# A change to a kernel

A Trainium2 kernel in Tile. Each change is traced through the code before it is run; then its result is given, and at the end why.

## The inputs

From the reference program:

~~~python
D_MODEL = 1024
BATCH = 1
SEQ = 512
DEPTH = 1
RET_HEADS = 4
RET_DK = 64
RET_DV = 128
RET_QK = RET_HEADS * RET_DK
RET_V = RET_HEADS * RET_DV
CHUNK = 128
FOX_HEADS = 8
FOX_DH = 64
FOX_W = FOX_HEADS * FOX_DH
Q_BLOCK = 128
D_FF = -(-8 * D_MODEL // (3 * 256)) * 256
ROPE_BASE = 10000.0
EPS = 1e-6
IN_SIZES = (RET_QK, RET_QK, RET_V, RET_V, FOX_W, FOX_W, FOX_W, FOX_HEADS, D_MODEL, D_MODEL)
IN_COLS = sum(IN_SIZES)
kernel_name = "hybrid_retention_fox_gated_block"
_drawn_inputs = setup_inputs
def setup_inputs(seed: int = 0) -> dict:
    key = jax.random.key(seed)
    ks = jax.random.split(key, 16)
    f32 = jnp.float32
    nrm = lambda k, shp: jax.random.normal(k, shp, f32)
    L = DEPTH
    return {
        "x": nrm(ks[0], (BATCH, SEQ, D_MODEL)),
        "g_mix": 1.0 + 0.02 * nrm(ks[1], (L, D_MODEL)),
        "w_in": nrm(ks[2], (L, D_MODEL, IN_COLS)) * D_MODEL ** -0.5,
        "b_forget": 1.0 + 0.5 * nrm(ks[3], (L, FOX_HEADS)),
        "g_ret_norm": 1.0 + 0.02 * nrm(ks[4], (L, RET_V)),
        "w_ret_o": nrm(ks[5], (L, RET_V, D_MODEL)) * RET_V ** -0.5,
        "g_fox_q": 1.0 + 0.02 * nrm(ks[6], (L, FOX_DH)),
        "g_fox_k": 1.0 + 0.02 * nrm(ks[7], (L, FOX_DH)),
        "w_fox_o": nrm(ks[8], (L, FOX_W, D_MODEL)) * FOX_W ** -0.5,
        "w_out": nrm(ks[9], (L, D_MODEL, D_MODEL)) * D_MODEL ** -0.5,
        "g_ffn": 1.0 + 0.02 * nrm(ks[10], (L, D_MODEL)),
        "w_gate": nrm(ks[11], (L, D_MODEL, D_FF)) * D_MODEL ** -0.5,
        "w_up": nrm(ks[12], (L, D_MODEL, D_FF)) * D_MODEL ** -0.5,
        "w_down": nrm(ks[13], (L, D_FF, D_MODEL)) * D_FF ** -0.5,
    }
def setup_inputs(seed=0):
    import zlib
    import numpy as np
    out = dict(_drawn_inputs(seed))
    spreads = {}
    factors = {'g_mix': 3.226, 'g_ret_norm': 8.0, 'g_fox_q': 8.0, 'g_fox_k': 8.0, 'g_ffn': 11.645}
    for name, (base, spread) in spreads.items():
        noise = np.random.default_rng([zlib.crc32(name.encode()), seed]).standard_normal(out[name].shape)
        drawn = base * np.exp(spread * noise) if base else spread * noise
        out[name] = __import__('jax').numpy.asarray(drawn.astype(out[name].dtype))
    for name, factor in factors.items():
        out[name] = (out[name] * factor).astype(out[name].dtype)
    return out
~~~

## The kernel

This version passes the check below. Parts that the changes do not touch are left out, as marked.

~~~python
from contextlib import ExitStack
import numpy as np
import concourse.bass as bass
import concourse.tile as tile
from concourse import mybir
from concourse._compat import with_exitstack
F32 = mybir.dt.float32
F32R = mybir.dt.float32r
I32 = mybir.dt.int32
BF16 = mybir.dt.bfloat16
AF = mybir.ActivationFunctionType
ALU = mybir.AluOpType
AX = mybir.AxisListType
P = 128
D = 1024
S = 512
NT = S // P
NK = D // P
RH, RDK, RDV = 4, 64, 128
FH, FD = 8, 64
# ... lines 21 to 26 left out
PAD_CST, PAD_FTOK, PAD_SM = 104, 104, 32
# ... lines 28 to 46 left out
def block_kernel(ctx: ExitStack, tc, x, xT, c_early, c_tab, c_late, w_qf, w_tok, w_vg, w_a, w_y, w_o, w_gu, w_gl, w_dn, w_dh, out):
    nc = tc.nc
    PS = bass.MemoryType.PSUM
    tt, ts, stt = nc.vector.tensor_tensor, nc.vector.tensor_scalar, nc.vector.scalar_tensor_tensor
    act = nc.scalar.activation
    pinned = [False, None]
    def after(ins, prev):
        tc.add_manual_dep(ins.ins, prev.ins.name, mybir.DependencyInfo(mybir.DependencyClass.NoSync, mybir.DependencyReason.DATA), reason="order")
    def in_order(ins):
        if pinned[0]:
            if pinned[1] is not None:
                after(ins, pinned[1])
            pinned[1] = ins
    def mm(o, **kw):
        in_order(nc.tensor.matmul(o, **kw))
    def turn(o, src):
        in_order(nc.tensor.transpose(out=o, in_=src, identity=ident))
    def f32(ap):
        return ap.bitcast(F32)
    cst = tc.alloc_tile_pool(name="cst", bufs=1, side="left")
    wp = tc.alloc_tile_pool(name="wp", bufs=1, side="left")
    ftok = tc.alloc_tile_pool(name="ftok", bufs=1, side="left")
    rtok = tc.alloc_tile_pool(name="rtok", bufs=1, side="left")
    drp = tc.alloc_tile_pool(name="drp", bufs=1, space=bass.MemoryType.DRAM)
    rwk = tc.alloc_tile_pool(name="rwk", bufs=2, side="left")
    sm = ctx.enter_context(tc.tile_pool(name="sm", bufs=2, side="right"))
    hp = tc.alloc_tile_pool(name="hp", bufs=1, side="right")
    bp = tc.alloc_tile_pool(name="bp", bufs=1, side="right")
    ps = tc.alloc_tile_pool(name="ps", bufs=2, space=PS)
    def bank(tag):
        return ps.tile([P, 512], F32, name=tag, tag=tag, bufs={"acc": 4, "sc": 2, "tp": 2}[tag])
    ce = cst.tile([P, C_EARLY], F32, name="ce")
    ss1 = cst.tile([P, NT], F32, name="ss1")
    rstd1 = cst.tile([P, NT], F32, name="rstd1")
    ones = cst.tile([P, P], F32, name="ones")
    gq = cst.tile([P, 1], F32, name="gq")
    r1 = cst.tile([P, S], F32, name="r1")
    cst.tile([P, PAD_CST], F32, name="pad")
    sm.tile([P, PAD_SM], F32, name="pad", tag="pad", bufs=1)
    warm = rwk.tile([P, 512], BF16, name="warm")
    nc.vector.memset(warm, 0.0)
    cold = sm.tile([P, 2], F32, name="cold", tag="cold", bufs=1)
    nc.gpsimd.memset(cold, 0.0)
    ctab = cst.tile([P, C_TAB], F32, name="ctab")
    ident, tri, mask = (ctab[:, o:o + P] for o in (T_ID, T_TRI, T_MASK))
    def rsqrt(dst, ss, inv_n, shape, nm, pool=None, behind=None):
        v = (pool or sm).tile(shape, F32, name=nm + "v", tag=nm + "v", bufs=1 if pool else 2)
        yi = (pool or sm).tile(shape, I32, name=nm + "y", tag=nm + "y", bufs=1 if pool else 2)
        a = (pool or sm).tile(shape, F32, name=nm + "a", tag=nm + "a", bufs=1 if pool else 2)
        y = yi.bitcast(F32)
        first = ts(out=v, in0=ss, scalar1=inv_n, scalar2=EPS, op0=ALU.mult, op1=ALU.add)
        if behind is not None:
            after(first, behind)
        ts(out=yi, in0=v.bitcast(I32), scalar1=1, scalar2=None, op0=ALU.logical_shift_right)
        ts(out=yi, in0=yi, scalar1=-1.0, scalar2=float(0x5F3759DF), op0=ALU.mult, op1=ALU.add)
        for i in range(3):
            stt(out=a, in0=y, scalar=-0.5, in1=y, op0=ALU.mult, op1=ALU.mult)
            tt(out=a, in0=a, in1=v, op=ALU.mult)
            last = stt(out=dst if i == 2 else y, in0=a, scalar=1.5, in1=y, op0=ALU.add, op1=ALU.mult)
        return last
# ... lines 107 to 115 stand in the diff
        turns[n] += 1
        return pool, pools.count(pool)
    def load_w(src, width=1024):
        pool, bufs = next_pool(raw_pools, 0)
        raw = pool.tile([P, WU if pool is wp else 1024], F32, name="raw", tag="raw", bufs=bufs)
        load_w.last = nc.sync.dma_start(out=raw[:, :width], in_=src)
        return raw
    def split_raw(raw, width=1024):
        pool, bufs = next_pool(part_pools, 1)
        h = pool.tile([P, WP if pool is wp else 1024], F32R, name="wh", tag="wh", bufs=bufs)
        l = pool.tile([P, WP if pool is wp else 1024], F32R, name="wl", tag="wl", bufs=bufs)
        split_raw.last = (nc.scalar.copy(out=h[:, :width], in_=raw[:, :width]),
                          tt(out=l[:, :width], in0=raw[:, :width], in1=f32(h)[:, :width], op=ALU.subtract))
        return h, l
    def split_w(src, width=1024):
        h, l = split_raw(begun.pop(0) if begun else load_w(src, width), width)
        if coming:
            begun.append(load_w(*coming.pop(0)))
        return h, l
    begun, coming = [], []
    def gmix(k):
        return ce[:, C_GMIX + k:C_GMIX + k + 1]
    def gffn(k):
        return ce[:, C_GFFN + k:C_GFFN + k + 1]
    def three(o, sh, sl, mh, ml, first, last):
        mm(o, lhsT=sh, rhs=mh, start=first, stop=False)
        mm(o, lhsT=sh, rhs=ml, start=False, stop=False)
        mm(o, lhsT=sl, rhs=mh, start=False, stop=last)
    def split_ps(src, h, l):
        nc.scalar.copy(out=h, in_=src)
        tt(out=l, in0=src, in1=f32(h), op=ALU.subtract)
    xh = hp.tile([P, NK, S], F32R, name="xh")
    xl = hp.tile([P, NK, S], F32R, name="xl")
    xf = [rtok.tile([P, 4, S], F32, name="xf", tag=f"rtok{i}") for i in range(2)]
    xs = [ftok.tile([P, 2, D], F32, name="xs", tag=n) for n in ("qf", "kf")]
    raws = [wp.tile([P, WU], F32, name="raw", tag="raw", bufs=RAW) for u in range(2)]
    spare = ftok.tile([P, 2, 1024], F32, name="spare", tag="vf")
    raws += [spare[:, u, :] for u in range(2)]
    first_units = [[wp.tile([P, WP], F32R, name=n, tag=n, bufs=WB) for n in ("wh", "wl")] for u in range(4)]
    for k in range(NK):
        u, cs = k // 2, slice(k % 2 * 512, k % 2 * 512 + 512)
        raw, xk, (h, l) = raws[u][:, cs], xf[k // 4][:, k % 4, :], first_units[u]
        load = nc.sync.dma_start(out=xk, in_=xT[:, k, :])
        if k == 0:
            nc.scalar.dma_start(out=ce, in_=c_early)
            nc.scalar.copy(out=cold[:, 0:1], in_=cold[:, 1:2])
# ... lines 162 to 165 left out
        act(out=xh[:, k, :], in_=xk, func=AF.Copy, scale=gmix(k))
        first = nc.vector.tensor_copy(out=h[:, cs], in_=raw)
        low = stt(out=xl[:, k, :], in0=xk, scalar=gmix(k), in1=f32(xh)[:, k, :], op0=ALU.mult, op1=ALU.subtract)
        if k == 0:
            after(low, first)
            head = first
        tt(out=l[:, cs], in0=raw, in1=f32(h)[:, cs], op=ALU.subtract)
    accs = [bank(("sc", "tp")[t // 2]) for t in range(NT)]
    pinned[0] = True
    for k in range(NK):
# ... lines 176 to 178 left out
        if k < 2:
            for n, (a, b) in enumerate(((xh, h), (xl, h), (xh, l))):
                for t in range(NT):
                    mm(accs[t], lhsT=a[:, k, tqs[t]], rhs=b[:, cs], start=k + n == 0, stop=False)
# ... lines 183 to 196 left out
    for k in range(NK):
        xk = xf[k // 4][:, k % 4, :]
        act(out=xk, in_=xk, func=AF.Copy, scale=gmix(k))
# ... lines 200 to 203 left out
    nc.gpsimd.tensor_scalar_mul(gq, ce[:, C_GQ:C_GQ + 1], FD ** -0.5)
    gk = ce[:, C_GK:C_GK + 1]
    def broadcast_cols(r, dst, wide=None, behind=None):
        pb = bank("tp")
        if wide is not None:
            one = nc.vector.tensor_copy(out=wide, in_=r.rearrange("p (t o) -> p t o", o=1).broadcast_to([P, NT, P]))
            if behind is not None:
                after(one, behind)
        for t in range(NT):
            if wide is None:
                rb = sm.tile([P, P], F32, name="rb", tag="rb")
                ts(out=rb, in0=ones, scalar1=r[:, t:t + 1], scalar2=None, op0=ALU.mult)
            turn(pb[:, t * P:(t + 1) * P], rb if wide is None else wide[:, t, :])
        nc.scalar.copy(out=dst, in_=pb)
    def tok_group(src, evac, cuts=(512,), done=(), behind=None):
        u = 0
        for c, w in enumerate(cuts):
            accs = [bank("acc") for _ in range(NT)]
            kpu = 1024 // (w // 256 * 256)
            for k in range(NK):
                if k % kpu == 0:
                    h, l = done[u] if u < len(done) else split_w(src(u, w * kpu), w * kpu)
                    if behind is not None and u == len(done):
                        after(split_raw.last[0], behind)
# ... lines 228 to 238 left out
    class Fill:
        def __init__(self, *gens):
            self.gens, self.debt = list(gens), 0.0
        def step(self):
# ... lines 243 to 248 left out
        def __call__(self, us):
            self.debt += us
            while self.debt > 0:
                c = self.step()
# ... lines 253 to 256 left out
        def until(self, left):
            while len(self.gens) > left:
                self.step()
    def evac_to(dst, func):
        def f(t, c, acc):
            act(out=dst[:, t, :], in_=acc, func=func, scale=rstd1[:, t:t + 1])
# ... lines 263 to 268 left out
    HS = S // 2
    A11, A12, A21, A22 = ((0, 0), (1, 0), (0, HS), (1, HS))
    sums = ftok.tile([P, 2, 4, HS], F32, name="sums", tag="vf")
    def x_sum(n, p, q, op, behind=None):
        for i in range(2):
            to = sums[:, n, 2 * i:2 * i + 2, :]
            p_, q_ = (to if b is None else xv[i][:, :, b[0], b[1]:b[1] + HS] for b in (p, q))
            one = tt(out=to, in0=p_, in1=q_, op=op)
            if behind is not None:
                after(one, behind)
# ... lines 279 to 282 left out
    def split_to_parts(src, h, l):
        nc.scalar.copy(out=h, in_=src)
        tt(out=l, in0=src, in1=f32(h), op=ALU.subtract)
    def x_block(b):
        return lambda j, tp: tuple(f[:, 2 * j + b[0], b[1] + tp * P:b[1] + (tp + 1) * P] for f in (xh, xl))
    def halves_of(block, add=None, behind=None):
        parts = []
        for v in range(2):
            if add is not None:
                one = tt(out=block[:, v, :], in0=block[:, v, :], in1=add[:, v, :], op=ALU.add)
                if behind is not None:
                    after(one, behind)
            parts.append(split_raw(block[:, v, :]))
        return parts
    def products(os, parts, stat, new, by_bank=False):
        steps = [(j, tp) for j in range(4) for tp in range(2)]
        for j, tp in sorted(steps, key=lambda s: s[1]) if by_bank else steps:
# ... lines 300 to 302 left out
            for n, (a, b) in enumerate(((sh, h), (sl, h), (sh, l))):
                mm(os[tp], lhsT=a, rhs=b[:, cs], start=new and j + n == 0, stop=j == 3 and n == 2, skip_group_check=not new)
    def squares(t, behind):
        junk = ftok.tile([P, D], BF16, name="junk", tag="sq", bufs=1)
        one = act(out=junk, in_=xs[t // 2][:, t % 2, :], func=AF.Square, accum_out=ss1[:, t:t + 1])
        after(one, behind)
        return one
    def add_to(block, v, other, behind=None):
        one = tt(out=block[:, v, :], in0=block[:, v, :], in1=other[:, v, :], op=ALU.add)
        if behind is not None:
            after(one, behind)
    z_ = [bank("acc") for _ in range(2)]
    x_ = [bank("acc") for _ in range(2)]
# ... lines 316 to 318 left out
    sq = squares(1, squares(0, split_raw.last[0]))
    b11_low = split_raw.last[1]
# ... lines 321 to 323 left out
    after(split_raw.last[0], sq)
    sq = squares(3, squares(2, split_raw.last[0]))
    t1.append(split_raw(B11[:, 1, :]))
    after(split_raw.last[0], sq)
    t1_low = split_raw.last[1]
    us = [ftok.tile([P, 4, 512], F32, name="u", tag=n) for n in ("qf", "kf")]
    for tp in range(2):
        nc.scalar.copy(out=us[tp][:, 0, :], in_=x_[tp])
# ... lines 332 to 334 left out
    def queue(ins):
        after(ins, turn_of[0])
        turn_of[0] = ins
        return ins
    def half(block, v):
        parts = split_raw(block[:, v, :])
        queue(split_raw.last[1])
        return parts
    def sum_half(block, v, other):
        queue(tt(out=block[:, v, :], in0=block[:, v, :], in1=other[:, v, :], op=ALU.add))
    def x_parts(n, p, q, op):
        for i in range(2):
            to = sums[:, n, 2 * i:2 * i + 2, :]
            p_, q_ = (to if b is None else xv[i][:, :, b[0], b[1]:b[1] + HS] for b in (p, q))
            queue(tt(out=to, in0=p_, in1=q_, op=op))
    def x_low(n):
        h = bp.tile([P, 4, HS], F32R, name="sh", tag="sh", bufs=2)
        l = bp.tile([P, 4, HS], F32R, name="sl", tag="sl", bufs=2)
        nc.scalar.copy(out=h, in_=sums[:, n])
        queue(tt(out=l, in0=sums[:, n], in1=f32(h), op=ALU.subtract))
# ... lines 355 to 358 left out
    b3_cast = split_raw.last[0]
    products(x_, b3, s2, False)
    turn_of[0] = rsqrt(rstd1, ss1, 1.0 / D, [P, NT], "n1", behind=turn_of[0])
    for tp in range(2):
        after(nc.scalar.copy(out=us[tp][:, 3, :], in_=z_[tp]), b3_cast)
    for t in range(NT):
        evac_to(rz, AF.Copy)(t, 0, accs[t])
    for tp in range(2):
        nc.scalar.copy(out=us[tp][:, 1, :], in_=x_[tp])
# ... lines 368 to 370 left out
    y_ = [bank("sc") for _ in range(2)]
# ... lines 372 to 379 left out
    for tp in range(2):
        nc.scalar.copy(out=us[tp][:, 2, :], in_=x_[tp])
# ... lines 382 to 385 left out
    wide = ftok.tile([P, NT, P], F32, name="wide", tag="sq", bufs=1)
# ... lines 387 to 392 left out
    for tp in range(2):
        queue(tt(out=vr[:, tp, :], in0=y_[tp], in1=us[tp][:, 0, :], op=ALU.add))
    queue_q = split_raw(load_w(w_qf[0, :, :1024]))
    queue(split_raw.last[1])
    turn_act = [split_raw.last[0]]
    def act_queue(ins):
        after(ins, turn_act[0])
        turn_act[0] = ins
    def scaled(o, bank_, t):
        act_queue(act(out=o, in_=bank_, func=AF.Copy, scale=rstd1[:, t:t + 1]))
    def gate_of(t):
        act_queue(act(out=gs[:, t, :], in_=gs[:, t, :], func=AF.Silu, scale=rstd1[:, t:t + 1]))
    products(x_, b7, x_block(A22), False, by_bank=True)
    for tp in range(2):
        queue(tt(out=gs[:, tp, :], in0=z_[tp], in1=us[tp][:, 1, :], op=ALU.subtract))
    for tp in range(2):
        queue(tt(out=gs[:, tp + 2, :], in0=us[tp][:, 3, :], in1=us[tp][:, 2, :], op=ALU.subtract))
    for tp in range(2):
# ... lines 411 to 420 left out
    orh = orp.tile([P, RH, S], F32R, name="orh")
    orl = orp.tile([P, RH, S], F32R, name="orl")
# ... lines 423 to 429 left out
    fox = {}
    def ret_rotate(t):
        z5 = rz[:, t, :].rearrange("p (a h s d) -> p a h s d", a=2, h=RH, s=2)
        z1, z2 = z5[:, :, :, 0, :], z5[:, :, :, 1, :]
        c = cosv[:, t].broadcast_to([P, 2, RH, 32])
        s = sinv[:, t].broadcast_to([P, 2, RH, 32])
# ... lines 436 to 439 left out
        first = gp.tensor_tensor(out=ta, in0=z1, in1=c, op=ALU.mult)
        if t == 0:
            tc.add_manual_dep(first.ins, last_low.ins.name, mybir.DependencyInfo(mybir.DependencyClass.Sync, mybir.DependencyReason.DATA), reason="GpSimd's part comes behind most of the sums")
        gp.tensor_tensor(out=tb, in0=z2, in1=s, op=ALU.mult)
# ... lines 444 to 446 left out
        gp.tensor_tensor(out=tcc, in0=z1, in1=s, op=ALU.mult)
        gp.tensor_tensor(out=td, in0=z2, in1=c, op=ALU.mult)
        gp.tensor_tensor(out=r5[:, :, :, 1, :], in0=tcc, in1=td, op=ALU.add)
        kz = rwk.tile([P, 256], F32, name="kz", tag="kz")
        last = gp.tensor_tensor(out=kz.rearrange("p (h d) -> p h d", h=RH), in0=rot[:, 256:512].rearrange("p (h d) -> p h d", h=RH),
                         in1=ce[:, C_ZETA:C_ZETA + RH].rearrange("p (h o) -> p h o", o=1).broadcast_to([P, RH, RDK]), op=ALU.mult)
        ret[t].update(rot=rot, kz=kz, rotated=last)
    def ret_turn(t):
        rot = ret[t]["rot"]
        rT = rwk.tile([P, 6, P], F32, name="rT", tag="rT")
        pt = bank("tp")
        for j in range(4):
            turn(pt[:, j * P:(j + 1) * P], rot[:, j * P:(j + 1) * P])
        nc.scalar.copy(out=rT[:, 0:4, :], in_=pt.rearrange("p (j q) -> p j q", j=4))
        tt(out=rT[:, 4:6, :], in0=rT[:, 0:2, :], in1=xiT, op=ALU.mult)
        ret[t].update(rT=rT)
    def ret_scores(t):
        rT, kz = ret[t]["rT"], ret[t]["kz"]
        sT = rwk.tile([P, 512], F32, name="sT", tag="sT")
        sps = [bank("tp") for e in range(2)]
        for e, sp in enumerate(sps):
            rows = slice(e * 64, (e + 1) * 64)
            for a in range(2):
                mm(sp[:, a * P:(a + 1) * P], lhsT=rT[rows, 2 + a, :], rhs=rT[rows, a, :], start=True, stop=True)
            tt(out=sT[:, e * 256:(e + 1) * 256], in0=sp[:, 0:256], in1=dec[:, e * 256:(e + 1) * 256], op=ALU.mult)
        ret[t].update(sT=sT)
        if t < NT - 1:
            kv = (ret[t - 1]["o"][0] if t else bank("sc"))[:, 256:512]
            for h in range(RH):
                rows = slice((h % 2) * 64, (h % 2 + 1) * 64)
                mm(kv[rows, (h // 2) * P:(h // 2 + 1) * P], lhsT=kz[:, h * RDK:(h + 1) * RDK], rhs=vr[:, t, h * P:(h + 1) * P], start=True, stop=True)
# ... lines 478 to 480 left out
            else:
                st = ret[t]["st"]
                for a in range(2):
                    stt(out=sn[:, a, :], in0=st[:, a, :], scalar=ce[:, C_GCH + a:C_GCH + a + 1], in1=kv[:, a * P:(a + 1) * P], op0=ALU.mult, op1=ALU.add)
            ret[t + 1].update(st=sn)
    def ret_values(t):
        rT, sT = ret[t]["rT"], ret[t]["sT"]
        o = [bank("sc") for e in range(2)]
        pairs = [(e, a, slice(a * P, (a + 1) * P)) for e in range(2) for a in range(2)]
        for e, a, os in pairs:
            h = 2 * a + e
            mm(o[e][:, os], lhsT=sT[:, (2 * e + a) * P:(2 * e + a + 1) * P], rhs=vr[:, t, h * P:(h + 1) * P], start=t == 0 or a == 0, stop=t == 0, skip_group_check=t > 0)
        if t:
            for e, a, os in pairs:
                rows = slice(e * 64, (e + 1) * 64)
                mm(o[e][:, os], lhsT=rT[rows, 4 + a, :], rhs=ret[t]["st"][rows, a, :], start=False, stop=True, skip_group_check=True)
        ret[t].update(o=o)
    def ret_norm(t):
        o = ret[t]["o"]
        o = [o[h % 2][:, (h // 2) * P:(h // 2 + 1) * P] for h in range(RH)]
        mv = sm.tile([P, RH, 2], F32, name="mv", tag="mv")
        bs = sm.tile([P, RH, 6], F32, name="bs", tag="bs")
        r4 = sm.tile([P, RH], F32, name="r4", tag="r4")
        for h in range(RH):
            first = nc.vector.bn_stats(out=bs[:, h, :], in_=o[h])
            if "fz" in fox:
                after(first, fox["fz"])
# ... lines 508 to 510 left out
        for h in range(RH):
            hs = slice(h * P, (h + 1) * P)
            ts(out=og[:, hs], in0=o[h], scalar1=mv[:, h, 0:1], scalar2=r4[:, h:h + 1], op0=ALU.subtract, op1=ALU.mult)
        ret[t].update(og=og)
    def ret_out(t):
        og = ret[t]["og"]
        after(gp.tensor_tensor(out=gs[:, t, :], in0=gs[:, t, :], in1=gret, op=ALU.mult), ret[1]["rotated"])
        tt(out=og, in0=og, in1=gs[:, t, :], op=ALU.mult)
        pt = bank("tp")
        for h in range(RH):
            turn(pt[:, h * P:(h + 1) * P], og[:, h * P:(h + 1) * P])
        tq = slice(t * P, (t + 1) * P)
        split_ps(pt.rearrange("p (h q) -> p h q", h=RH), orh[:, :, tq], orl[:, :, tq])
    vf = ftok.tile([P, NT, FH * FD], F32, name="vf", tag="vf")
    qf = ftok.tile([P, NT, FH * FD], F32, name="qf", tag="qf")
    kf = ftok.tile([P, NT, FH * FD], F32, name="kf", tag="kf")
    fz = ftok.tile([P, NT, FH], F32, name="fz")
    def head_norm(z):
        s8 = sm.tile([P, NT, FH], F32, name="s8", tag="s8")
        def one(t):
            sq = ftok.tile([P, 512], F32, name="sq", tag="sq", bufs=1)
            act(out=sq, in_=z[:, t, :], func=AF.Square)
            nc.vector.tensor_reduce(out=s8[:, t, :], in_=sq.rearrange("p (h d) -> p h d", h=FH), axis=AX.X, op=ALU.add)
            if t == NT - 1:
                r8 = sm.tile([P, NT, FH], F32, name="r8", tag="r8")
                rsqrt(r8.rearrange("p t h -> p (t h)"), s8.rearrange("p t h -> p (t h)"), 1.0 / FD, [P, NT * FH], "n8")
                for u in range(NT):
                    z3 = z[:, u, :].rearrange("p (h d) -> p h d", h=FH)
                    gp.tensor_tensor(out=z3, in0=z3, in1=r8[:, u, :].rearrange("p (h o) -> p h o", o=1).broadcast_to([P, FH, FD]), op=ALU.mult)
                normed.append(z)
        return one
    normed = []
    qnorm, knorm = head_norm(qf), head_norm(kf)
    def evac_qf(t, c, acc):
        sc = rstd1[:, t:t + 1]
        act(out=qf[:, t, c * 256:c * 256 + 256], in_=acc[:, 0:256], func=AF.Copy, scale=sc)
        if c:
            fox["fz"] = stt(out=fz[:, t, :], in0=acc[:, 256:264], scalar=sc, in1=ce[:, C_BF:C_BF + FH], op0=ALU.mult, op1=ALU.add)
            qnorm(t)
    def evac_kf(t, c, acc):
        act(out=kf[:, t, :], in_=acc, func=AF.Copy, scale=rstd1[:, t:t + 1])
        knorm(t)
    def fox_bias(h):
        cb = fwk.tile([P, S], F32, name="cb", tag="cb", bufs=CBUF)
# ... lines 555 to 560 stand in the diff
        for t in ts_:
            nc.vector.transpose(out=turn_heads.sq.rearrange("p b a t j -> p a b t j")[:, :, :, t, :], in_=z[:, t, :].rearrange("p (a b j) -> p a b j", a=4, b=4))
    def put_heads(z, sq, name):
        zd = drp.tile([4, 32, 4, 512], F32, name="zd", tag="zd" + name)
        zt = z.rearrange("p t f -> p (t f)").rearrange("p (u c j) -> p u c j", c=4, j=32)
        for c in range(4):
            put = nc.sync.dma_start(out=zd[:, :, c, :].rearrange("b j x -> j b x"), in_=sq[32 * c:32 * c + 32].rearrange("p b a t j -> p b (a t j)"))
            after(put, load_w.last)
        for c in range(4):
            nc.sync.dma_start(out=zt[:, :, c, :], in_=zd[:, :, c, :].rearrange("b j (u i) -> (b j) u i", i=32))
    def turn_q():
        if normed and "rotated" in ret[NT - 1]:
            if "q" not in fox:
                turn_heads(qf)
            elif fox["q"] == 2:
                put_heads(qf, turn_heads.sq, "q")
            fox["q"] = fox.get("q", 0) + 1
    def fox_prep(a, e, part):
        r, o = ((ra, rb), (rb, ra))[e]
        z, g = ((kf, gk), (qf, gq))[part]
        zr, gr = z[r, a, :], g[r]
        h = fwk.tile([P, S], F32R, name=("tk", "tq")[part], tag=f"{('tk', 'tq')[part]}{e}", bufs=1)
        act(out=h[r], in_=zr, func=AF.Copy, scale=gr)
        if part == 0:
            nc.sync.dma_start(out=f32(h)[o], in_=f32(h)[r])
        to = h[o] if part else kls[e][r]
        stt(out=to, in0=zr, scalar=gr, in1=f32(h)[r], op0=ALU.mult, op1=ALU.subtract)
        fox[("k", "q")[part], e] = h
    def fox_scores(a, e, i):
# ... lines 590 to 633 stand in the diff
            if k % 4 == 0:
                h, l = split_w(src(k // 4))
            for m2 in range(2):
                fs = slice(k % 4 * 256 + m2 * P, k % 4 * 256 + m2 * P + P)
                three(accs[m2], h[:, fs], l[:, fs], mh[:, k, :], ml[:, k, :], k == 0, k == 4 * nu - 1)
                if k == 4 * nu - 1:
                    evac(m2, accs[m2])
                yield S * MM3
    sig = {}
    def gates(mp, which=(0, 1)):
        for g in which:
            def evac(m2, acc):
                sg = sgp.tile([P, S], F32, name="sg", tag="sg", bufs=SG)
                tt(out=sg, in0=acc, in1=r1, op=ALU.mult)
                sig[g, 2 * mp + m2] = sg
            yield from feat(lambda u: w_a[g, mp, u], 2, xh, xl, evac)
    pinned[0] = True
    fill = Fill(tok_group(lambda u, width: w_qf[u, :, :width], evac_qf, (256, 264), (queue_q,), turn_act[0]),
                tok_group(unit(1), evac_kf), tok_group(unit(0), evac_to(vf, AF.Copy)), gates(0), gates(1), gates(2), gates(3, (0,)))
    coming += [(w_qf[u, :, :w * 4], w * 4) for u, w in ((1, 256), (2, 264), (3, 264))] + [(w_tok[g, u], 1024) for g in (1, 0) for u in range(4)]
    begun += [load_w(*coming.pop(0)) for _ in range(2)]
    ret_rotate(0)
    fill(RF[0])
    broadcast_cols(rstd1, r1, wide, turn_of[0])
    ret_turn(0)
    ret_rotate(1)
    fill(RF[1])
    ret_scores(0)
    for t in range(NT):
        fill(RF[2])
        if t + 1 < NT:
            ret_turn(t + 1)
            if t + 2 < NT:
                ret_rotate(t + 2)
        if t:
            fill(RF[3])
            ret_out(t - 1)
        turn_q()
        fill(RF[3])
        turn_q()
# ... lines 674 to 677 left out
    fill(RF[4])
# ... lines 679 to 681 left out
    fill.until(5)
    turn_q()
    turn_heads(kf, range(2, NT))
    fzf = fz.rearrange("p t h -> p (t h)")
    fa = ftok.tile([P, NT * FH], F32, name="fa")
    lf = ftok.tile([P, NT, FH], F32, name="lf")
    lff = lf.rearrange("p t h -> p (t h)")
    stt(out=fa, in0=fzf, scalar=-1.0, in1=fzf, op0=ALU.mult, op1=ALU.max)
    act(out=fa, in_=fa, func=AF.Exp, scale=-1.0)
    act(out=fa, in_=fa, func=AF.Ln, bias=1.0)
    stt(out=lff, in0=fzf, scalar=0.0, in1=fa, op0=ALU.min, op1=ALU.subtract)
    lp = ftok.tile([P, NT - 1, FH], F32, name="lp")
    nc.vector.tensor_copy(out=lp[:, 0, :], in_=lf[:, 0, :])
    for j in range(1, NT - 1):
        tt(out=lp[:, j, :], in0=lp[:, j - 1, :], in1=lf[:, j, :], op=ALU.add)
    fill(CF[0])
    cps = bank("tp")
    mm(cps[:, :NT * FH], lhsT=tri, rhs=lff, start=True, stop=False)
    mm(cps[:, FH:NT * FH], lhsT=ones, rhs=lp.rearrange("p t h -> p (t h)"), start=False, stop=True)
    cs = ftok.tile([P, NT, FH], F32, name="cs")
    ftok.tile([P, PAD_FTOK], F32, name="pad")
    nc.vector.tensor_copy(out=cs, in_=cps[:, 0:NT * FH].rearrange("p (t h) -> p t h", t=NT))
    put_heads(kf, turn_heads.sq, "k")
    rwk.release()
    rtok.release()
    fill(CF[1])
    pc = bank("tp")
    for t in range(NT):
        turn(pc[0:FH, t * P:(t + 1) * P], cs[:, t, :])
    cT = ftok.tile([FH, S], F32, name="cT", tag="sq", bufs=1)
    nc.vector.tensor_scalar_mul(cT, pc[0:FH, :], -1.0)
    cd = drp.tile([FH, S], F32, name="cd")
    nc.sync.dma_start(out=cd, in_=cT)
    fwk = tc.alloc_tile_pool(name="fwk", bufs=2, side="left")
    ofp = tc.alloc_tile_pool(name="ofp", bufs=1, side="right")
    kls = [fwk.tile([P, S], F32R, name="kl", tag=f"kl{e}", bufs=1) for e in range(2)]
    for e, o in enumerate((rb, ra)):
        gp.memset(f32(kls[e])[o], 0.0)
    fill(CF[2])
    for part in range(2):
        fox_prep(0, 0, part)
    fill(CF[3])
    fill(PF)
# ... lines 725 to 746 stand in the diff
    ftok.release()
    mgp = tc.alloc_tile_pool(name="mgp", bufs=1, side="left")
    mgh = mgp.tile([P, NK, S], F32R, name="mgh")
    mgl = mgp.tile([P, NK, S], F32R, name="mgl")
    for mp in range(4):
        if mp > 0:
            fill.until(3 - mp)
            if mp == 3:
                run(gates(mp, (1,)))
        ys = []
        for g, (yh, yl) in enumerate(((orh, orl), (ofh, ofl))):
            run(feat(lambda u: w_y[g, mp], 1, yh, yl, lambda m2, acc: ys.append(acc)))
        for m2 in range(2):
            m = 2 * mp + m2
            s0, s1 = sig[0, m], sig[1, m]
            for sg in (s0, s1):
                after(act(out=sg, in_=sg, func=AF.Sigmoid), fox["last"])
            tt(out=s0, in0=ys[m2], in1=s0, op=ALU.mult)
            tt(out=s1, in0=ys[2 + m2], in1=s1, op=ALU.mult)
            tt(out=s0, in0=s0, in1=s1, op=ALU.add)
            nc.scalar.copy(out=mgh[:, m, :], in_=s0)
            tt(out=mgl[:, m, :], in0=s0, in1=f32(mgh)[:, m, :], op=ALU.subtract)
    ofp.release()
    sgp.release()
    orp.release()
    hp.release()
    HT = S // 2
    xp = tc.alloc_tile_pool(name="xp", bufs=1, side="right")
    x1 = xp.tile([P, NK, S], F32, name="x1")
    xfh = [xp.tile([P, 7, HT], F32R, name="xfh", tag=f"xfh{j}") for j in range(4)]
    xfl = [xp.tile([P, 7, HT], F32R, name="xfl", tag=f"xfl{j}") for j in range(4)]
    s4 = xp.tile([P, 4, HT], F32, name="s4", tag="s4")
    wq = tc.alloc_tile_pool(name="wq", bufs=1, side="right")
    tmp = tc.alloc_tile_pool(name="tmp", bufs=1, side="left")
    sqs = r1
    A11, A21, A12, A22, S1, S2, S3 = range(7)
    S4 = A21
    for i in range(4):
        nc.sync.dma_start(out=x1[:, 2 * i:2 * i + 2, :], in_=xT[:, 2 * i:2 * i + 2, :])
    def split_x(j, at, f):
        cast = nc.scalar.copy(out=xfh[j][:, at, :], in_=f)
        tt(out=xfl[j][:, at, :], in0=f, in1=f32(xfh[j])[:, at, :], op=ALU.subtract)
        return cast
    def x_sums(j):
        fx = tmp.tile([P, 7, HT], F32, name="fx", tag="fx")
        for m2 in range(2):
            act(out=fx[:, 2 * m2:2 * m2 + 2, :], in_=x1[:, 2 * j + m2, :].rearrange("p (s t) -> p s t", s=2), func=AF.Copy, scale=gffn(2 * j + m2))
        tt(out=fx[:, S1, :], in0=fx[:, A21, :], in1=fx[:, A22, :], op=ALU.subtract)
        tt(out=fx[:, S2, :], in0=fx[:, S1, :], in1=fx[:, A11, :], op=ALU.subtract)
        tt(out=fx[:, S3, :], in0=fx[:, A11, :], in1=fx[:, A21, :], op=ALU.subtract)
        tt(out=s4[:, j, :], in0=fx[:, S2, :], in1=fx[:, A12, :], op=ALU.add)
        split_x(j, slice(S1, S3 + 1), fx[:, S1:S3 + 1, :])
    for mp in range(4):
        def evac_o(m2, acc):
# ... lines 801 to 804 left out
            act(out=hi, in_=xn, func=AF.Copy, scale=gffn(m))
            stt(out=lo, in0=xn, scalar=gffn(m), in1=f32(hi), op0=ALU.mult, op1=ALU.subtract)
            if m == 0:
                act(out=sqs, in_=xn, func=AF.Square)
            else:
                sq2 = tmp.tile([P, S], F32, name="sq2", tag="sq2")
                act(out=sq2, in_=xn, func=AF.Square)
                gp.tensor_tensor(out=sqs, in0=sqs, in1=sq2, op=ALU.add)
        for n, _ in enumerate(feat(lambda u: w_o[mp, u], 2, mgh, mgl, evac_o)):
# ... lines 814 to 832 left out
    def part(raw, pinned_=True):
        w2 = raw.shape[-1]
        h, l = (f[:, :w2] for f in ring_parts())
        part.cast = nc.scalar.copy(out=h, in_=raw)
# ... lines 837 to 843 left out
        queue(tt(out=raws[g][b][v], in0=raws[g][b][v], in1=raws[g][c][v], op=ALU.add))
# ... lines 845 to 847 left out
    def gu(os, parts, slot, new, w, by=1):
        steps = [(j, tp) for j in range(4) for tp in range(2)]
        for j, tp in sorted(steps, key=lambda s: (s[0] // by, s[1], s[0])):
# ... lines 851 to 853 left out
            for n, (a, b) in enumerate(((sh, h), (sl, h), (sh, l))):
                mm(os[tp][:, :w], lhsT=a, rhs=b[:, cs], start=new and j + n == 0, stop=j == 3 and n == 2, skip_group_check=not new)
# ... lines 856 to 859 left out
    def prepare(k):
# ... lines 861 to 866 left out
        cast = nc.scalar.copy(out=h, in_=raw)
        if n > 0:
            after(cast, prepare.last)
        tt(out=l, in0=raw, in1=f32(h), op=ALU.subtract)
        if n % 4 == 2:
            prepare.hl = wq.tile([P, 4, S], F32R, name="hl", tag="b2")
        hl = (xp.tile([P, 2, S], F32R, name="hl", tag="s4") if n % 4 == 0 else fq.tile([P, 2, S], F32R, name="hl", tag="b2f") if n % 4 == 1
              else prepare.hl[:, 2 * (n % 4) - 4:2 * (n % 4) - 2, :])
        ph, pl = (hl[:, i, :].rearrange("p (s t) -> p s t", s=2) for i in range(2))
        prepare.last = nc.scalar.copy(out=ph, in_=h_tile(k))
        if n > 0:
            after(prepare.last, cast)
        prepare.low = tt(out=pl, in0=h_tile(k), in1=f32(ph), op=ALU.subtract)
        parts_of[k] = (h, l, hl[:, 0, :], hl[:, 1, :])
    def p_sums(j):
        fx = wq.tile([P, 4, HT], F32, name="fx", tag="b1")
        a11, a21, a12, a22 = (pf[:, s2, 2 * j + m2, :] for m2 in range(2) for s2 in range(2))
        after(tt(out=fx[:, 0, :], in0=a21, in1=a22, op=ALU.subtract), prepare.low)
        tt(out=fx[:, 1, :], in0=fx[:, 0, :], in1=a11, op=ALU.subtract)
        tt(out=fx[:, 2, :], in0=a11, in1=a21, op=ALU.subtract)
        tt(out=fx[:, 3, :], in0=fx[:, 1, :], in1=a12, op=ALU.add)
        after(split_x(j, A11, a11), prepare.last)
# ... lines 889 to 906 left out
    def put_h(g, cs):
        for c in cs:
            pb = bank("tp")
            for t in range(NT):
                turn(pb[:, t * P:(t + 1) * P], hs[g][t][:, c * P:(c + 1) * P])
            nc.scalar.copy(out=h_tile(4 * g + c), in_=pb.rearrange("p (s t) -> p s t", s=2))
    SQUARES = range(5)
    def turn_squares(g, t, pinned_=True):
        to = squares[g, t // 2].rearrange("p b c t j -> p c b t j")[:, :, :, t % 2, :]
        turned = nc.vector.transpose(out=to, in_=hs[g][t].rearrange("p (c b j) -> p c b j", c=4, b=4))
# ... lines 917 to 919 left out
    def put_squares(g, half, which=range(16)):
        for i in which:
            a, b = i // 4, i % 4
            to = pf[32 * b:32 * b + 32, half, 4 * g:4 * g + 4, :].rearrange("p c (t a j) -> p (c t) a j", t=2, a=4)
            nc.sync.dma_start(out=to[:, :, a, :], in_=squares[g, half][32 * a:32 * a + 32, b].rearrange("p c t j -> p (c t) j"))
# ... lines 925 to 927 left out
    for g, w in enumerate(GROUPS):
# ... lines 929 to 932 left out
        x_, z_, y_ = [bank("acc") for _ in range(2)], [bank("acc") for _ in range(2)], [bank("sc") for _ in range(2)]
        def keep(slot, os, behind=None):
            for tp in range(2):
                copy = nc.scalar.copy(out=u_(tp, slot), in_=os[tp][:, :w])
                if behind:
                    after(copy, behind)
# ... lines 939 to 961 left out
        if g == 0:
            pb = bank("tp")
            for t in range(NT):
                mm(pb[:, t:t + 1], lhsT=sqs[:, t * P:(t + 1) * P], rhs=ones[:, 0:1], start=True, stop=True)
# ... lines 966 to 971 left out
        def gate_0():
            for tp in range(2):
                queue(tt(out=u_(tp, 0), in0=y_[tp][:, :w], in1=u_(tp, 0), op=ALU.add))
                act(out=u_(tp, 0), in_=u_(tp, 0), func=AF.Silu, scale=rstd2[:, tp:tp + 1])
# ... lines 976 to 1007 left out
        for tp in range(2):
# ... lines 1009 to 1012 left out
        for tp in range(2):
            queue(tt(out=u_(tp, 1), in0=z_[tp][:, :w], in1=u_(tp, 1), op=ALU.subtract))
        for tp in range(2):
            queue(stt(out=u_(tp, 0), in0=u_(tp, 1), scalar=rstd2[:, tp:tp + 1], in1=u_(tp, 0), op0=ALU.mult, op1=ALU.mult))
# ... lines 1017 to 1020 left out
        for tp in range(2):
            act(out=u_(tp, 2), in_=x_[tp][:, :w], func=AF.Silu, scale=rstd2[:, tp + 2:tp + 3])
            queue(stt(out=u_(tp, 2), in0=u_(tp, 3), scalar=rstd2[:, tp + 2:tp + 3], in1=u_(tp, 2), op0=ALU.mult, op1=ALU.mult))
# ... lines 1024 to 1027 left out
    accs = [bank(("sc", "acc", "acc", "tp")[b // 2]) for b in range(8)]
# ... lines 1029 to 1043 left out
    for k in range(HALF + 2, NF):
        prepare(k)
        if k - HALF - 2 in (0, 2):
# ... lines 1047 to 1049 left out
            for t in range(2):
                after(turn_squares(SQUARES[-1], 2 * half + t, False), prepare.low)
# ... lines 1052 to 1068 left out
    def split_to(src, tags):
# ... lines 1070 to 1074 left out
        split_to.last = nc.scalar.copy(out=h, in_=src), tt(out=l, in0=src, in1=f32(h), op=ALU.subtract)
        return h, l
    def factors(src, behind=None):
        raw, t = wtile("raw"), wtile("t")
        t13, t24 = t[:, 0:2, :], t[:, 2:4, :]
        nc.sync.dma_start(out=raw, in_=src)
        blocks = raw[:, 1:4, :]
        a = split_to(blocks, ("ah", "al"))
        tt(out=t13, in0=raw[:, 1:4:2, :], in1=raw[:, 0:1, :].broadcast_to([P, 2, 512]), op=ALU.add)
        factors.cast, c0 = split_to.last[0], split_to(t13, ("c0",))
        factors.casts = factors.cast, split_to.last[0]
        if behind:
            after(split_to.last[0], behind[0])
        tt(out=t24[:, 0, :], in0=t13[:, 0, :], in1=blocks[:, 2, :], op=ALU.add)
        tt(out=t24[:, 1, :], in0=t24[:, 0, :], in1=blocks[:, 1, :], op=ALU.add)
        c1 = split_to(t24, ("c1",))
        return {"B11": (a, 0), "B21": (a, 1), "B22": (a, 2), "T1": (c0, 0), "T3": (c0, 1), "T2": (c1, 0), "T4": (c1, 1)}
    def product(o, w, slot, new, js=range(4)):
        (h, l), i = w
        for j in js:
            fs = slice(j * P, (j + 1) * P)
            for n, (st, mv) in enumerate(((h, xfh), (h, xfl), (l, xfh))):
                first = new and j == 0 and n == 0
                mm(o, lhsT=st[:, i, fs], rhs=mv[j][:, slot, :], start=first, stop=j == 3 and n == 2, skip_group_check=not new)
    def half_products(w, q, casts=None):
        x, y, z = (bank(t)[:, 0:HT] for t in ("sc", "acc", "acc"))
# ... lines 1101 to 1103 left out
        nc.scalar.copy(out=u[:, 0, :], in_=x)
        product(x, w["T2"], S2, False)
        half_products.early = nc.scalar.copy(out=u[:, 3, :], in_=z)
        product(y, w["B21"], A12, True)
        nc.scalar.copy(out=u[:, 1, :], in_=x)
        product(x, w["T3"], S3, False)
        product(z, w["B22"], S4, False)
        third = nc.scalar.copy(out=u[:, 2, :], in_=x)
        if casts:
            after(casts[1], third)
        product(x, w["T4"], A22, False)
        half_products.last = nc.scalar.copy(out=q[:, 1, :], in_=x)
        return y, z, u
    def quarters(q, y, z, u):
        tt(out=q[:, 0, :], in0=y, in1=u[:, 0, :], op=ALU.add)
        tt(out=q[:, 2, :], in0=z, in1=u[:, 1, :], op=ALU.subtract)
        tt(out=q[:, 3, :], in0=u[:, 3, :], in1=u[:, 2, :], op=ALU.subtract)
# ... lines 1121 to 1126 left out
    for g in range(4):
# ... lines 1128 to 1130 left out
        rows = [out[m * P:(m + 1) * P, :] for m in (2 * g, 2 * g + 1)]
        if g < 3:
            quarters(o, *half_products(ws[g], o, factors.casts))
            put_x = tt(out=o, in0=o, in1=x1q[:, g], op=ALU.add)
            for a in range(2):
                nc.sync.dma_start(out=rows[a], in_=o[:, 2 * a:2 * a + 2, :].rearrange("p s t -> p (s t)"))
            continue
        w, xq = ws[g], x1q[:, g]
        x, y, z = (bank(t)[:, 0:HT] for t in ("sc", "acc", "acc"))
        u = u_tile()
        def put(i):
            nc.sync.dma_start(out=rows[i // 2][:, i % 2 * HT:i % 2 * HT + HT], in_=o[:, i, :])
        product(x, w["B11"], A11, True)
        product(z, w["T1"], S1, True)
        after(put_x, tt(out=u[:, 0, :], in0=x, in1=xq[:, 0, :], op=ALU.add))
        product(x, w["T2"], S2, False)
        tt(out=u[:, 3, :], in0=z, in1=xq[:, 3, :], op=ALU.add)
        product(y, w["B21"], A12, True)
        tt(out=u[:, 1, :], in0=xq[:, 2, :], in1=x, op=ALU.subtract)
        product(x, w["T3"], S3, False)
        tt(out=o[:, 0, :], in0=y, in1=u[:, 0, :], op=ALU.add)
        put(0)
        product(z, w["B22"], S4, False)
        tt(out=o[:, 3, :], in0=u[:, 3, :], in1=x, op=ALU.subtract)
        put(3)
        product(x, w["T4"], A22, False)
        tt(out=o[:, 2, :], in0=z, in1=u[:, 1, :], op=ALU.add)
        put(2)
        tt(out=o[:, 1, :], in0=x, in1=xq[:, 1, :], op=ALU.add)
        put(1)
# ... lines 1161 to 1166 left out
    drp.release()
    cst.release()
def _constants():
# ... lines 1170 to 1172 left out
    ang = (np.arange(S, dtype=f)[:, None] * inv[None, :]).astype(f).astype(np.float64)
# ... lines 1174 to 1192 left out
_OUTS = [((D, S), "float32")]
def _layout(i):
    a = {k: np.asarray(v) for k, v in i.items()}
    f = np.float32
    early = np.concatenate([
        a["g_mix"][0].reshape(NK, P).T, a["g_ffn"][0].reshape(NK, P).T,
        np.broadcast_to(a["b_forget"][0], (P, FH)),
        np.tile(a["g_fox_q"][0], 2)[:, None], np.tile(a["g_fox_k"][0], 2)[:, None], _CONST["zeta"], _CONST["gch"]], 1)
    tab = np.concatenate([_CONST["ident"], _CONST["tri"], _CONST["mask"]], 1)
    late = np.concatenate([_CONST["cos"], _CONST["sin"], _CONST["dec"], np.broadcast_to(a["g_ret_norm"][0], (P, RH * RDV)), _CONST["xi"]], 1)
    w = a["w_in"][0]
    def tok(m):
        return m.reshape(4, 2, P, m.shape[1]).transpose(0, 2, 1, 3).reshape(4, P, -1)
    def fm(m):
        k, n = m.shape
        return m.reshape(k // 512, 4, P, n // 256, 256).transpose(3, 0, 2, 1, 4).reshape(n // 256, k // 512, P, 1024)
    def halves(m):
        k, n = m.shape
        v = m.reshape(k // 256, 2, P, n // 256, 2, P)
        v = np.stack([v[:, 0, :, :, 1], v[:, 0, :, :, 0], v[:, 1, :, :, 0], v[:, 1, :, :, 1]])
        return v.transpose(3, 2, 0, 1, 4).reshape(n // 256, P, 4, k // 2)
    def pair_blocks(a0, a1):
        v = np.stack([m.reshape(2, 2, 2, P, -1)[:, :, o] for o, m in ((0, a1), (0, a0), (1, a0), (1, a1))])
        return v.transpose(0, 1, 3, 2, 4).reshape(4, 2, P, -1)
    qf = np.zeros((4, P, 4 * 264), f)
    for u in range(4):
        c = w[u % 2 * 512:u % 2 * 512 + 512, 1536 + u // 2 * 256:1792 + u // 2 * 256]
        if u // 2:
            c = np.concatenate([c, w[u % 2 * 512:u % 2 * 512 + 512, 3072:3080]], 1)
        qf[u, :, :4 * c.shape[1]] = c.reshape(4, P, -1).transpose(1, 0, 2).reshape(P, -1)
    r = {
        "x": a["x"][0], "xT": a["x"][0].T.reshape(NK, P, S).transpose(1, 0, 2),
        "c_early": early, "c_tab": tab, "c_late": late,
        "w_qf": qf,
        "w_tok": np.stack([tok(w[:, c:c + 512]) for c in (2560, 2048, 0)]),
        "w_vg": pair_blocks(w[:, 512:1024], w[:, 1024:1536]),
        "w_a": np.stack([fm(w[:, 3080:4104]), fm(w[:, 4104:5128])]),
        "w_y": np.stack([fm(a["w_ret_o"][0])[:, 0], fm(a["w_fox_o"][0])[:, 0]]),
        "w_o": fm(a["w_out"][0]),
        "w_gu": np.stack([pair_blocks(*(a[n][0][:, c:c + 512] for n in ("w_gate", "w_up"))) for c in range(0, 2560, 512)]),
        "w_gl": pair_blocks(*(a[n][0][:, 2560:] for n in ("w_gate", "w_up"))),
        "w_dn": a["w_down"][0][1024:].reshape(NF - 8, P, 2, D // 2),
        "w_dh": halves(a["w_down"][0][:1024]),
    }
    return {k: np.ascontiguousarray(v) for k, v in r.items()}
# ... lines 1238 to 1244 stand in the diff
        args.append(nc.dram_tensor(f"in_{name}_dram", v.shape, mybir.dt.from_np(v.dtype), kind="ExternalInput").ap())
    for i, (shape, dtype) in enumerate(_OUTS):
        args.append(nc.dram_tensor(f"out_{i}_dram", shape, mybir.dt.from_np(np.dtype(dtype)), kind="ExternalOutput").ap())
    with tile.TileContext(nc) as tc:
        block_kernel(tc, *args)
    r = _run(nc, [arrays], core_ids=[0])
    return r.results[0]["out_0_dram"].T.reshape(1, S, D)
~~~

## The check

Each version is built for the chip and then run in the instruction-level simulator with its race detector on. The run must end, and the outputs must be finite and agree with the reference within bounds. A version can fail by a data race, a semaphore race, a deadlock, NaN or inf, wrong values, a read of memory that it has not written, or a refusal by the build. The simulator fills memory that was never written with NaN and refuses most reads of bytes that still belong to an earlier tile. Tile gives a tile its slot at its first write; tiles of one tag take their slots in the order in which the code first writes them, while other ready work may be reordered; a deadlock over slots is found when the kernel is built. The race detector takes semaphore waits and drains, with what follows from them, as order. Queue order serves between TensorE's matmuls and transposes, except in the row-tile case below; on another engine it does not order a compute instruction's write after an earlier compute instruction's read, whatever the distance. It also counts as data races, when nothing orders them, two engines on one PSUM bank and 32-partition quadrant, reads included; two matmuls from different row tiles of one tiling mode into one bank and quadrant; and two Pool instructions in which different Q7 cores both read or both write the same 16 partitions, the cores being counted from each operand's start partition. A wait on an engine's compute instruction covers its earlier compute instructions. Most reads of SBUF or PSUM bytes last written under another tensor's name are refused, padding included.

## Change 1, to the kernel above

~~~diff
--- before.py
+++ after.py
@@ -107,9 +107,9 @@
     for n in WARM:
         mm(bank("tp")[:, :n], lhsT=warm[:, 0:P], rhs=warm[:, :n], start=True, stop=True)
     WU, WP = 1056, 1152
-    RAW, WB, SG, PT, CBUF = 2, 3, 14, 2, 2
-    RF, CF, PF, SF, LAG = (5.72, 4.64, 5.6, 4.6, 11.2), (3.0, 2.0, 2.26, 4.0), 5.9, (0.63, 0.83, 1.57, 1.4), 3
-    VF = 1.8
+    RAW, WB, SG, PT, CBUF = 2, 3, 14, 3, 2
+    RF, CF, PF, SF, LAG = (5.72, 4.64, 5.6, 4.6, 11.2), (3.0, 2.0, 2.26, 4.0), 5.9, (0.63, 0.83, 1.57, 1.4), 2
+    VF, VLAG = 1.8, 7
     raw_pools, part_pools, turns = [wp] * RAW, [wp] * WB, [0, 0]
     def next_pool(pools, n):
         pool = pools[turns[n] % len(pools)]
@@ -555,6 +555,7 @@
         nc.sync.dma_start(out=cb, in_=cd[h:h + 1, :].broadcast_to([P, S]))
         return cb
     ra, rb = slice(0, FD), slice(FD, P)
+    TRI, PSQ = (0, 3, 5, 6), 2
     def turn_heads(z, ts_=range(NT)):
         if 0 in ts_:
             turn_heads.sq = rtok.tile([P, 4, 4, NT, 32], F32, name="zsq", tag="rz")
@@ -590,44 +591,58 @@
         tq, tk, kl = fox["q", e], fox["k", e], kls[e]
         if i == NT - 1:
             fox["cb"] = fox_bias(2 * a + e)
-            fox["pT", a, e] = fwk.tile([P, 3 * 384 + S], F32, name="pT", tag="pT", bufs=PT)
+            if e == 0:
+                fox["rs", a] = sm.tile([P, 2, NT], F32, name="rs", tag="rs", bufs=2)
         cb = fox["cb"]
         n = (i + 1) * P
         m = max(n, 256)
         qs = slice(i * P, n)
         gp.tensor_tensor(out=cb[:, qs], in0=cb[:, qs], in1=mask, op=ALU.add)
-        sc = bank("sc")
+        sc = bank(("sc", "tp")[i % 2])
         mm(sc[:, :m], lhsT=tq[:, qs], rhs=tk[:, :m], start=True, stop=False)
         mm(sc[:, :m], lhsT=tq[:, qs], rhs=kl[:, :m], start=False, stop=True)
         pr = fwk.tile([P, n], F32, name="pr", tag=f"pr{i}", bufs=1)
         nm = sm.tile([P, 1], F32, name="nm", tag="nm", bufs=4)
-        rs = sm.tile([P, 1], F32, name="rs", tag="rs", bufs=4)
-        ri = sm.tile([P, 1], F32, name="ri", tag="ri", bufs=4)
         nc.vector.tensor_tensor_reduce(out=pr[:, :n], in0=cb[:, :n], in1=sc[:, :n], scale=-1.0, scalar=3e38,
                                        op0=ALU.add, op1=ALU.min, accum_out=nm)
-        fox["last"] = act(out=pr[:, :n], in_=pr[:, :n], func=AF.Exp, scale=-1.0, bias=nm, accum_out=rs)
-        nc.vector.reciprocal(out=ri, in_=rs)
-        ts(out=pr[:, :n], in0=pr[:, :n], scalar1=ri, scalar2=None, op0=ALU.mult)
+        fox["last"] = act(out=pr[:, :n], in_=pr[:, :n], func=AF.Exp, scale=-1.0, bias=nm, accum_out=fox["rs", a][:, e, i:i + 1])
         fox["pr", a, e, i] = pr
     def fox_turn(a, e, i):
-        pr, pT = fox["pr", a, e, i], fox["pT", a, e]
-        pt = bank("tp")
-        for j in range(i + 1):
-            turn(pt[:, j * P:(j + 1) * P], pr[:, j * P:(j + 1) * P])
-        row = pT[:, i * P:(i + 1) * P]
-        dst = bass.AP(tensor=row.tensor, offset=row.offset, ap=[row.ap[0], [384, i + 1], [1, P]])
-        src = pt[:, :(i + 1) * P].rearrange("p (j q) -> p j q", j=i + 1)
-        if i == 3:
-            nc.vector.tensor_copy(out=dst, in_=src)
-        else:
-            nc.scalar.copy(out=dst, in_=src)
+        if i == NT - 1:
+            fox["sq"] = fwk.tile([P, 4, 10, 32], F32, name="psq", tag="psq", bufs=PSQ)
+        pr, to = fox["pr", a, e, i], fox["sq"].rearrange("p b c j -> p c b j")
+        squares_ = pr.rearrange("p (k b j) -> p k b j", b=4, j=32)
+        for k0, k1, step in ((0, min(i, 1), 3), (2, i, 1)):
+            if k1 >= k0:
+                c = TRI[k0] + i
+                nc.vector.transpose(out=to[:, c:c + (k1 - k0) * step + 1:step], in_=squares_[:, k0:k1 + 1])
+    def fox_put(a, e):
+        pd = drp.tile([4, 32, 4, 320], F32, name="pd", tag=f"pd{e}")
+        put = nc.sync.dma_start(out=pd.rearrange("g m b x -> (g m) (b x)"), in_=fox["sq"].rearrange("p b c j -> p (b c j)"))
+        after(put, load_w.last)
+        pT = fox["pT", a, e] = fwk.tile([P, 4, 320], F32, name="pT", tag="pT", bufs=PT)
+        for b in range(4):
+            nc.sync.dma_start(out=pT[32 * b:32 * b + 32], in_=pd[:, :, b, :].rearrange("g m x -> m g x"))
+        if e:
+            ri = sm.tile([P, 2, NT], F32, name="ri", tag="ri", bufs=2)
+            nc.vector.reciprocal(out=ri, in_=fox["rs", a])
+            rd = drp.tile([2, NT, P], F32, name="rd", tag="rd")
+            after(nc.sync.dma_start(out=rd.rearrange("e i p -> p e i"), in_=ri), load_w.last)
+            rw = fox["rw", a] = fwk.tile([P, S], F32, name="rw", tag="rw", bufs=1)
+            for h, rows in enumerate((ra, rb)):
+                nc.sync.dma_start(out=rw[rows], in_=rd[h:h + 1].rearrange("o i p -> o (i p)").broadcast_to([FD, S]))
     def fox_values(a):
         av = bank("sc")
-        for j in range(NT):
+        o = av.rearrange("p (g i j) -> p g i j", g=4, i=NT)
+        for k in range(NT):
+            c = TRI[k] + k
             for e in range(2):
-                mm(av[e * FD:(e + 1) * FD, j * P:], lhsT=vf[:, j, (2 * a + e) * FD:(2 * a + e + 1) * FD],
-                   rhs=fox["pT", a, e][:, j * 512:j * 384 + 512], start=j == 0, stop=j == NT - 1)
-        split_ps(av, ofh[:, a, :], ofl[:, a, :])
+                mm(o[e * FD:(e + 1) * FD, :, k:, :].rearrange("p g i j -> p g (i j)"), lhsT=vf[:, k, (2 * a + e) * FD:(2 * a + e + 1) * FD],
+                   rhs=fox["pT", a, e][:, :, 32 * c:32 * (c + NT - k)], start=k == 0, stop=k == NT - 1)
+        o = o.rearrange("p g i j -> p i g j")
+        tt(out=o, in0=o, in1=fox["rw", a].rearrange("p (i g j) -> p i g j", i=NT, g=4), op=ALU.mult)
+        h, l = (f[:, a, :].rearrange("p (i g j) -> p i g j", i=NT, g=4) for f in (ofh, ofl))
+        split_ps(o, h, l)
     def feat(src, nu, mh, ml, evac):
         accs = [bank("acc") for _ in range(2)]
         for k in range(4 * nu):
@@ -725,22 +740,26 @@
     ofh = ofp.tile([P, 4, S], F32R, name="ofh")
     ofl = ofp.tile([P, 4, S], F32R, name="ofl")
     chain = [(a, e, i) for a in range(4) for e in range(2) for i in reversed(range(NT))]
-    for s in range(len(chain) + LAG + 2):
+    for s in range(len(chain) + VLAG):
         if s < len(chain) and s % 8 < 2:
             fox_prep(s // 8, 1, s % 8)
         if s % 8 in (4, 5) and s // 8 < 3:
             fox_prep(s // 8 + 1, 0, s % 8 - 4)
         if s < len(chain):
             fox_scores(*chain[s])
-        v = s - LAG - 1
+        v = s - VLAG
         if v >= 0 and v % 8 == 7:
-            fill(VF + 2.0 * (v == len(chain) - 1))
+            fill(VF)
             if v == 7:
                 fill.until(4)
             fox_values(v // 8)
         if LAG <= s < len(chain) + LAG:
             fox_turn(*chain[s - LAG])
+            if s % 4 == (LAG + 3) % 4:
+                fox_put(*chain[s - LAG][:2])
         fill(SF[chain[s][2]] if s < len(chain) else SF[0] + 0.8)
+    fill(VF)
+    fox_values(3)
     fill.until(3)
     pinned[0] = False
     fwk.release()
@@ -1238,7 +1257,7 @@
 def kernel(**inputs):
     import concourse.bacc as _bacc
     from concourse.bass_utils import run_bass_kernel_spmd as _run
-    nc = _bacc.Bacc("TRN2", target_bir_lowering=False, num_devices=1)
+    nc = _bacc.Bacc("TRN2", target_bir_lowering=False, num_devices=1, dynamic_dma_scratch_size=1024)
     arrays, args = {}, []
     for name, v in _layout(inputs).items():
         arrays[f"in_{name}_dram"] = v
~~~

### Trace

1. Hunks in order.
   - Constants: `PT` 2→3, `LAG` 3→2, new `VLAG` 7.
   - `TRI`, `PSQ` added.
   - `fox_scores`: `pT` allocation removed, `rs` becomes one [P,2,NT] tile per `a` (pool `sm`, bufs 2), scores alternate tags `sc`/`tp`, and the reciprocal and scaling go.
   - `fox_turn`: TensorE turns become `nc.vector.transpose` into `psq` (2 bufs).
   - `fox_put`: new DRAM tiles `pd0`, `pd1`, `rd`, and SBUF tiles `pT`, `ri`, `rw`.
   - `fox_values`: 3-D matmul operands, an in-place PSUM multiply, a 4-D split.
   - Driver loop: new `v`, a put every fourth step, a trailing `fox_values(3)`.
   - `Bacc(... dynamic_dma_scratch_size=1024)`.

2. Block index. `TRI[k]+i` gives 0..3 for k=0, 4..6 for k=1 (3+i), 7,8 for k=2 and 9 for k=3: ten distinct blocks, matching the 10 in `psq`. In `fox_turn` at i=3, the first pass has c=3 and slice 3:7:3 → 3,6; the second has c=5+3=8 and slice 8:10 → 8,9. At i=2: 2,5 and 7. At i=1: slice 1:5:3 → 1,4, and the second pass is skipped since k1=1<2. At i=0: slice 0:1:3 → 0. All ten are written before the put, so there is no NaN.

3. Transpose semantics. VectorE turns 32×32 blocks only. So `psq[32g+m, b, c, q]` = pr_i[row 32g+q, key 128k+32b+m]. `pd` keeps (g m) by (b x). The reads `pd[:, :, b, :].rearrange("g m x -> m g x")` land in `pT[32b+m, g, 32c+q]`. Partition is now the key inside block k, which is what `vf[:, k, ...]` contracts over. The 32b destination starts use dim 0 for partitions, as DMA requires.

4. `fox_values`. For k=0: c=0, rhs [P,4,128], output `o[.., :, 0:, :]` → [64,4,128]. For k=1: c=4, 32*4:32*7, 96 wide, i=1..3. For k=3: c=9, 288:320, 32 wide, i=3. Widths agree, and i,j merge (strides 32,1). `start` at k=0 covers all 512 columns of its quadrants, and e=0 and e=1 write partitions 0-63 and 64-127, different quadrants, so neither start clears the other's bits (the Trainium skill's PSUM page: clearing is per bank and written quadrant). Both use the full 128 rows, hence one row tile.

5. Is the in-place multiply legal? `tt(out=o, in0=o, in1=rw...)` has one PSUM tensor input, one SBUF input, and a 4-byte output; the PSUM page allows one PSUM input and 4-byte writes on VectorE. Column order is `(g i j)` in the bank viewed as i g j, against `rw` (i g j): query 128i+32g+j on both sides. `ofh` has the same order, so the result is back in natural order. The split copies and subtracts in fp32/F32R as before.

6. Normaliser. `accum_out=fox["rs", a][:, e, i:i+1]` fills all eight columns by (a,1,0). `ri[p,e,i]` goes to `rd[e,i,p]`, then row e is flattened (i p)=128i+p and broadcast to 64 partitions, e=0 on `ra`, e=1 on `rb`, the partitions where `av` holds head e. The sum contains exp(0)=1 from the subtracted maximum, so the reciprocal is finite. Division after the product equals division before it.
   The `rd` write has a last DRAM step of 128 elements: one descriptor per element, 8 per partition, 1024 in all, far below 65,535 per engine. It is slow, not wrong.

7. Driver by hand. `fox_turn` runs at s=2..33. `s % 4 == (LAG + 3) % 4` is s%4==1: s=5 is chain[3]=(0,0,0); s=9 (0,1,0); s=33 (3,1,0). Each put follows its i=0 turn, before the next `psq` at s=6. Values run at v=7,15,23: s=14,22,30. The loop is `range(32+7)`, s≤38, and v=31 at s=38 calls `fox_values(3)` as well. The trailing call repeats it.

8. Does the repeat harm? It takes a fresh `sc` bank, restarts with `start=k == 0`, reads `pT` and `rw` of a=3, multiplies its own new bank once, and writes the same values into `ofh[:,3]`. Nothing is accumulated twice, and no later `pT` or `rw` is allocated. It is wasted work only; Tile orders the rewrite.

9. Slots. `pT` (3): first writes at s=5,9,13,17,21,25,29,33. The one at 17 needs (0,0), last read at 14; 25 needs (1,0), read at 22; 29 needs (1,1), read at 22; 33 needs (2,0), read at 30. `rw` (1): 9, 17, 25, 33 against reads 14, 22, 30, 38. `rs` (2): a=2 at s=16, a=0's reciprocal at s=9. `pr{i}` (1): write s, turn s+2, next write s+4. `psq` (2) likewise points backwards in program order. PSUM: each `sc`/`tp` score tile is consumed by its own reduce, and each `av` by its multiply and split; `fill` at this stage takes `acc`. Every wait goes to earlier code, so no slot cycle.

10. `after(put, load_w.last)` ties the put to an already traced load on the same queue. That load waits on a `raw` slot freed by earlier splits, which may wait on earlier pinned matmuls, none needing the later put. No cycle. The DMA write then reads of `pd` and `rd` need a completion wait; Tile tracks DRAM tiles, as `cd` and `zd` are used through `drp`.

11. Space in `fwk`. Before, `pT` 2×1664×4=13312. After, `pT` 3×5120=15360, `psq` 2×5120=10240, `rw` 2048: 27648. Growth is 14336 bytes per partition. `sm` goes from 8 small slots for `rs`/`ri` to 4, a shrink. The scratch carveout is 16 KiB by the SBUF page; at 1024 bytes it gives 15360 back, if the argument counts bytes per partition. 15360−14336 leaves 1024 over what fitted before. The printed DMAs are issued from sync and scalar, which need no SBUF descriptor ring. The omitted lines could hold a GpSimd DMA; nothing printed shows one.

12. Neighbouring engines. Removed TensorE turns and the ACT/DVE copies out of `tp` take their banks' waits with them; the new score use of `tp` has its own Tile waits. ACT Exp writes `pr`, VectorE transposes read it, and Tile places the semaphore. `fox["last"]` is still an ACT instruction. `fox["pT", a, e]` is first written by DMAs under its own name on all 128 partitions (b=0..3) and all 1280 columns, before the matmuls.

13. Weighing. No certain fault is found; the doubled last call is redundant. The riskiest new access is the matmul read of `pT` after a DRAM round trip, closed by the four `pT[32 * b:32 * b + 32]` loads covering every byte, fed by all ten written blocks. The remaining doubt is the build: the scratch argument's exact effect on space, and the element-wise `rd` store. The forecast is a pass.

Verdict before the run: it passes the check (chance of passing: 80 in 100).

### Result

The version passed the check.

## Why change 1 passed

A near version read memory that it had not written, or went out of bounds:

~~~text
RuntimeError: Attempt to read data for sbuf tensor rs_1992 (id: 283) accessed memory that's partially uninitialized
~~~

From that version to this one:

~~~diff
--- before.py
+++ after.py
@@ -593,5 +593,5 @@
             fox["cb"] = fox_bias(2 * a + e)
             if e == 0:
-                fox["rs"] = sm.tile([P, 2, NT], F32, name="rs", tag="rs", bufs=2)
+                fox["rs", a] = sm.tile([P, 2, NT], F32, name="rs", tag="rs", bufs=2)
         cb = fox["cb"]
         n = (i + 1) * P
@@ -606,5 +606,5 @@
         nc.vector.tensor_tensor_reduce(out=pr[:, :n], in0=cb[:, :n], in1=sc[:, :n], scale=-1.0, scalar=3e38,
                                        op0=ALU.add, op1=ALU.min, accum_out=nm)
-        fox["last"] = act(out=pr[:, :n], in_=pr[:, :n], func=AF.Exp, scale=-1.0, bias=nm, accum_out=fox["rs"][:, e, i:i + 1])
+        fox["last"] = act(out=pr[:, :n], in_=pr[:, :n], func=AF.Exp, scale=-1.0, bias=nm, accum_out=fox["rs", a][:, e, i:i + 1])
         fox["pr", a, e, i] = pr
     def fox_turn(a, e, i):
@@ -626,5 +626,5 @@
         if e:
             ri = sm.tile([P, 2, NT], F32, name="ri", tag="ri", bufs=2)
-            nc.vector.reciprocal(out=ri, in_=fox["rs"])
+            nc.vector.reciprocal(out=ri, in_=fox["rs", a])
             rd = drp.tile([2, NT, P], F32, name="rd", tag="rd")
             after(nc.sync.dma_start(out=rd.rearrange("e i p -> p e i"), in_=ri), load_w.last)
~~~

The easiest place to break is the lifetime of the row sums across the lag. With `LAG` 2, `fox_put(0, 1)` runs at s=9. By then `fox_scores` has begun a=1: at s=8 it made a new tile in `fox["rs", a] = sm.tile([P, 2, NT], ...)`, and at s=9 `fox_scores` ran for (1,0,2) before the put.

Under the single name `fox["rs"]`, `nc.vector.reciprocal(out=ri, in_=fox["rs"])` therefore took the a=1 tile, where the code had traced writes to only two of eight columns (e=0, i=3 and i=2). That is the "partially uninitialized" read of an `rs` tensor in the message. The message does not name the reader; in the printed code this reciprocal is the only instruction that reads an `rs` tile.

The passing version keys the dictionary by `a`. The read in `fox_put` then takes the tile whose eight columns were written by (0,0,3) to (0,1,0), at s=0 to s=7. With `bufs=2` the a=1 tile has its own slot. The third tile, a=2, comes at s=16, after the s=9 reciprocal. The deciding rule comes from the code's order (a Python name binds when the line runs) and from the check's refusal of unwritten bytes. How the near version would behave on a chip is not run.

The trace in hindsight. The forecast was right. Steps 6 and 9 decided it: step 6 says all eight columns are filled by (a,1,0), and step 9 sets the reciprocal at s=9 against a=2 at s=16. Neither says that the a=1 tile already exists at s=8, so the role of the `a` key was passed over.

Recounted against the code: ten `TRI` blocks, puts at s=5 to 33, values at s=14, 22, 30 and 38, and 27648 − 13312 = 14336 bytes of growth.

Step 11's byte reading of the scratch argument and step 10's raw-slot waits were partly guesses. The pass settles that the build found space and no slot cycle, and that the repeated `fox_values(3)` does no harm in the simulator.

To carry over. When a consumer is delayed by a lag in a software pipeline, check that each name it looks up still means its own group's tile at that step. Compare the step where the producer rebinds the name with the step of the delayed read; slot counts alone do not show it.
